# A change to a kernel

A Trainium2 kernel in Tile. Each change is traced through the code before it is run; then its result is given, and at the end why.

## The inputs

From the reference program:

~~~python
D_MODEL = 1024
BATCH = 1
SEQ = 1024
DEPTH = 2
GRID_W = 64
N_HEADS = 16
N_KV_HEADS = 4
HEAD_DIM = D_MODEL // N_HEADS
GROUP = N_HEADS // N_KV_HEADS
Q_BLOCK = 128
ROPE_THETA = 10000.0
ATTN_QKV = N_HEADS * HEAD_DIM + 2 * N_KV_HEADS * HEAD_DIM
GLA_HEADS = 4
GLA_DK = D_MODEL // 2 // GLA_HEADS
GLA_DV = D_MODEL // GLA_HEADS
GLA_QK = GLA_HEADS * GLA_DK
GLA_V = GLA_HEADS * GLA_DV
GATE_RANK = 16
GATE_TAU = 16.0
GLA_CHUNK = 64
GLA_IN = 2 * GLA_QK + 2 * GLA_V + 2 * GATE_RANK
D_FF = 4 * D_MODEL
N_MIXERS = 2
N_ATTN = (DEPTH + 1) // 2
N_GLA = DEPTH // 2
EPS = 1e-6
kernel_name = 'hybrid_gqa_axialrope_bigla_sqrelu'
_drawn_inputs = setup_inputs
def setup_inputs(seed: int = 0) -> dict:
    key = jax.random.key(seed)
    ks = jax.random.split(key, 16)
    nrm = lambda k, shape, fan_in: jax.random.normal(k, shape, jnp.float32) * (fan_in ** -0.5)
    gain = lambda k, shape: 1.0 + 0.05 * jax.random.normal(k, shape, jnp.float32)
    return {
        'x': jax.random.normal(ks[0], (BATCH, SEQ, D_MODEL), jnp.float32),
        'norm_mix': gain(ks[1], (DEPTH, D_MODEL)),
        'norm_mlp': gain(ks[2], (DEPTH, D_MODEL)),
        'attn_w_qkv': nrm(ks[3], (N_ATTN, D_MODEL, ATTN_QKV), D_MODEL),
        'attn_q_norm': gain(ks[4], (N_ATTN, HEAD_DIM)),
        'attn_k_norm': gain(ks[5], (N_ATTN, HEAD_DIM)),
        'attn_w_o': nrm(ks[6], (N_ATTN, N_HEADS * HEAD_DIM, D_MODEL), N_HEADS * HEAD_DIM),
        'gla_w_in': nrm(ks[7], (N_GLA, D_MODEL, GLA_IN), D_MODEL),
        'gla_w_gate_up': nrm(ks[8], (N_GLA, 2, GATE_RANK, GLA_QK), GATE_RANK),
        'gla_b_gate': 0.1 * jax.random.normal(ks[9], (N_GLA, 2, GLA_QK), jnp.float32),
        'gla_out_norm': gain(ks[10], (N_GLA, GLA_DV)),
        'gla_w_o': nrm(ks[11], (N_GLA, GLA_V, D_MODEL), GLA_V),
        'mlp_w_in': nrm(ks[12], (DEPTH, D_MODEL, D_FF), D_MODEL),
        'mlp_w_out': nrm(ks[13], (DEPTH, D_FF, D_MODEL), D_FF),
        'final_norm': gain(ks[14], (D_MODEL,)),
    }
def setup_inputs(seed=0):
    import zlib
    import numpy as np
    out = dict(_drawn_inputs(seed))
    spreads = {}
    factors = {'attn_q_norm': 8.0, 'attn_k_norm': 8.0, 'gla_b_gate': 3.001, 'gla_out_norm': 2.938}
    for name, (base, spread) in spreads.items():
        noise = np.random.default_rng([zlib.crc32(name.encode()), seed]).standard_normal(out[name].shape)
        drawn = base * np.exp(spread * noise) if base else spread * noise
        out[name] = __import__('jax').numpy.asarray(drawn.astype(out[name].dtype))
    for name, factor in factors.items():
        out[name] = (out[name] * factor).astype(out[name].dtype)
    return out
~~~

## The kernel

This version passes the check below. Parts that the changes do not touch are left out, as marked.

~~~python
from contextlib import ExitStack
from functools import partial
from types import SimpleNamespace
import concourse.bass as bass
import concourse.tile as tile
from concourse import mybir
from concourse.masks import make_identity
F32 = mybir.dt.float32
F32R = mybir.dt.float32r
AF = mybir.ActivationFunctionType
ALU = mybir.AluOpType
AX = mybir.AxisListType
PSUM = bass.MemoryType.PSUM
DRAM = bass.MemoryType.DRAM
P = 128
D = 1024
S = 1024
KT = D // P
HN = S // 2
HALF = (slice(0, HN), slice(HN, S))
EPS = 1e-6
FF = 4096
NFT = FF // P
NPAIR = NFT // 2
# ... lines 25 to 30 stand in the diff
    def pool_of(stack, name, bufs=1, side=None):
        return stack.enter_context(tc.tile_pool(name=name, bufs=bufs, side=side, reuse_waits="tile"))
# ... lines 33 to 38 stand in the diff
        dram = top.enter_context(tc.tile_pool(name="dram", bufs=1, space=DRAM))
        nc.scalar.preload_act_table_set("natural_log_exp_and_others")
        colt = const.tile([P, NCOL], F32, name="colt")
        nc.sync.dma_start(out=colt, in_=cols)
        gneg = const.tile([P, NCOL], F32, name="gneg")
        nc.vector.tensor_scalar_mul(gneg, colt, -0.5)
        ident = const.tile([P, P], F32, name="ident")
        make_identity(nc, ident)
        ones_f = const.tile([P, P], F32, name="ones_f")
        nc.vector.memset(ones_f, 1.0)
        ones = const.tile([P, P], F32R, name="ones")
        nc.scalar.copy(out=ones, in_=ones_f)
# ... lines 51 to 56 stand in the diff
            nc.scalar.copy(out=hi, in_=src)
            (leng or nc.vector).tensor_tensor(out=lo, in0=src, in1=hi.bitcast(F32), op=ALU.subtract)
        def load_w(src, pool=None, tag="w", n=D):
            raw = env.raw.tile([P, D], F32, tag="raw", name="raw")
            nc.sync.dma_start(out=raw[:, :n], in_=src)
            pl = pool or wpool
            wh = pl.tile([P, D], F32R, tag=tag + "h", name=tag + "h")
            wl = pl.tile([P, D], F32R, tag=tag + "l", name=tag + "l")
            split(wh[:, :n], wl[:, :n], raw[:, :n])
            return wh, wl
# ... lines 67 to 70 left out
        def proj(tag, w, x, half):
            ps = bank(tag)
            for k in range(KT):
                ks = slice(k * P, k * P + P)
                mm3(ps, w[0][:, ks], w[1][:, ks], x[0][k][half], x[1][k][half], k == 0, k == KT - 1)
            return ps
        def halves(n):
            return [[None, None] for _ in range(n)]
        def newton(x, n, out=None):
            w = x.shape[-1]
            r0 = env.tmp.tile([P, HN], F32, tag="rs_r", name="rs_r")[:, :w]
            nc.scalar.activation(out=r0, in_=x, func=AF.Ln, bias=epst, scale=1.0 / n)
            nc.scalar.activation(out=r0, in_=r0, func=AF.Exp, scale=-0.5)
            t = env.tmp.tile([P, HN], F32, tag="rs_t", name="rs_t")[:, :w]
# ... lines 85 to 89 left out
        class SumSquares:
            def __init__(self, eng):
                self.eng, self.acc = eng, None
            def add(self, part, sq=None):
                sq = sq or env.tmp.tile([P, HN], F32, tag="sq", name="sq", bufs=2)[:, : part.shape[-1]]
                nc.scalar.activation(out=sq, in_=part, func=AF.Square)
                if self.acc is not None:
                    self.eng.tensor_tensor(out=sq, in0=self.acc, in1=sq, op=ALU.add)
                self.acc = sq
            def parts(self, ah=None, al=None):
                ah = ah or env.tmp.tile([P, HN], F32R, tag="sqh", name="sqh")
                al = al or env.tmp.tile([P, HN], F32R, tag="sql", name="sql")
                split(ah, al, self.acc)
                self.acc = ah, al
            def total(self, mat, tag="c"):
                if not isinstance(self.acc, tuple):
                    self.parts()
                ps = bank(tag)
                nc.tensor.matmul(ps, mat, self.acc[0], start=True, stop=False)
                nc.tensor.matmul(ps, mat, self.acc[1], start=False, stop=True)
                return ps
            def rms(self, n, out=None):
                return newton(self.total(ones), n, out)
        def gain_split(h, g, xh, xl, k, half, sums=None):
            xh[k][half] = big.tile([P, HN], F32R, tag="hi", name="xh")
            xl[k][half] = big.tile([P, HN], F32R, tag="lo", name="xl")
            gk = colt[:, g + k : g + k + 1]
            nc.scalar.activation(out=xh[k][half], in_=h, func=AF.Copy, scale=gk)
            if sums:
                sums.add(h)
            nc.vector.scalar_tensor_tensor(out=xl[k][half], in0=h, scalar=gk, in1=xh[k][half].bitcast(F32), op0=ALU.mult, op1=ALU.subtract)
        def by_token(r, half, rt):
            ps = bank("c")
            for i in range(4):
                nc.tensor.transpose(ps[:, i * P : i * P + P], r[:, i * P : i * P + P], ident)
            nc.scalar.activation(out=rt[:, half * 4 : half * 4 + 4], in_=ps.rearrange("p (a b) -> p a b", b=P)[:, :, 0], func=AF.Copy, scale=-0.5)
# ... lines 126 to 132 stand in the diff
            xh, xl, xr = halves(KT), halves(KT), halves(KT)
            rx = pool.tile([P, 2, HN], F32, name="rx")
            rx2 = pool.tile([P, 2, HN], F32, name="rx2")
            rt = const.tile([P, NCH], F32, name="rt")
            xstack = at.enter_context(ExitStack())
            xpool = pool_of(xstack, "xpool", 16)
            wk = [load_w(wqk[8])]
            for half in range(2):
                for k in range(KT):
                    xr[k][half] = xpool.tile([P, HN], F32, tag="xr", name="xr")
                    nc.sync.dma_start(out=xr[k][half], in_=xT[k][:, HALF[half]])
                if half == 0:
                    wk.append(load_w(wqk[9]))
# ... lines 146 to 149 left out
            xsums = [SumSquares(nc.vector) for _ in range(2)]
            wq = [load_w(wqk[i]) for i in range(2)]
            def x_squares(half):
                for k in range(KT):
                    xsums[half].add(xr[k][half], xr[k][half])
                xsums[half].parts(*[pool.tile([P, HN], F32R, tag=f"qo{2 * half + i}", name="xsq") for i in range(2)])
            tabs = pool.tile([P, 2, S], F32, name="tabs")
            nc.sync.dma_start(out=tabs, in_=rope[:, : 2 * S].rearrange("p (a b) -> p a b", a=2))
            def x_norm(half):
                xsums[half].rms(D, rx[:, half])
# ... lines 160 to 164 left out
            xstack.close()
# ... lines 166 to 168 left out
            def load_v(i):
                wvv.append(load_w(wv[i]))
            hooks += [lambda: None] * 3 + [partial(load_v, i) for i in range(2)]
            apool = pool_of(right, "apool", side="right")
            va = apool.tile([P, NCH, 2, 3, 64], F32R, name="va")
            vb = apool.tile([P, NCH, 2, 3, 64], F32R, name="vb")
            kp = pool_of(right, "kp", 2, side="right")
            qps = [pool_of(right, "qp", 1, side="right")]
            sp = pool_of(right, "sp", 2, side="right")
            kst, q1, q2, mx = {}, {}, {}, {}
            def load_k(g):
                a = kp.tile([P, S], F32R, tag="k1", name="k1")
                b = kp.tile([65, S], F32R, tag="k2", name="k2")
                rows = slice(g * 32, g * 32 + 32)
# ... lines 183 to 188 left out
            def load_q(h):
# ... lines 190 to 192 left out
                src, rows = q_dram[h // 4], slice((h % 4) * 32, (h % 4) * 32 + 32)
# ... lines 194 to 213 left out
            blk_f = pool.tile([P, HN], F32, tag="t2", name="blk_f")[:, :P]
            nc.sync.dma_start(out=blk_f, in_=rope[:, 2 * S :])
            nc.scalar.copy(out=blk, in_=blk_f)
            def qk_tile(t, w=None):
                w = w or [load_w(wqk[2 * t]), load_w(wqk[2 * t + 1])]
                ga, gb = (C_KA, C_KB) if t == 4 else (C_QA, C_QB)
                for half in range(2):
# ... lines 221 to 224 left out
                    sums = SumSquares(nc.vector)
# ... lines 226 to 238 left out
            def products(half, a, b):
                cc, ss = tabs[:, 0, HALF[half]], tabs[:, 1, HALF[half]]
                out = []
                for i, (u, v, op) in enumerate(((a, b, ALU.subtract), (b, a, ALU.add))):
                    t1 = pool.tile([P, HN], F32, tag=f"t1{i}", name="t1", bufs=2)
                    t2 = pool.tile([P, HN], F32, tag="t2", name="t2")
# ... lines 245 to 249 left out
            def rotate(t, half, sums, ab, out):
                sl = HALF[half]
# ... lines 252 to 279 left out
                    vft = env.tmp.tile([P, HN], F32, tag="sq", name="vf", bufs=2)
# ... lines 281 to 296 left out
            oh, ol = halves(KT), halves(KT)
# ... lines 298 to 300 left out
            def scores(h, half, c):
                g, cs, sl = h // 4, slice(c * P, c * P + P), HALF[half]
                ps = bank("a")
                nc.tensor.matmul(ps, kst[g][0][:, cs], q1[h][:, sl], start=True, stop=False)
                nc.tensor.matmul(ps, kst[g][1][:, cs], q2[h][:, sl], start=False, stop=True)
                p = pp.tile([P, HN], F32, tag="p", name="p", bufs=3)
                phh = pp.tile([P, HN], F32R, tag="ph", name="ph")
# ... lines 308 to 314 left out
                (nc.vector if c % 2 == 0 else nc.gpsimd).tensor_tensor(out=pll, in0=p, in1=phh.bitcast(F32), op=ALU.subtract)
                queue.append((h, half, c, phh, pll))
            def values():
                h, half, c, phh, pll = queue.pop(0)
                g = h // 4
                if c == 0:
                    out_bank[0] = bank("c")
                po = out_bank[0]
                two = slice(g % 2, g % 2 + 2)
# ... lines 324 to 327 left out
                if h % 2 == 0:
                    oh[h // 2][half] = big.tile([P, HN], F32R, tag="hi", name="oh")
                    ol[h // 2][half] = big.tile([P, HN], F32R, tag="lo", name="ol")
                dst_h, dst_l = oh[h // 2][half], ol[h // 2][half]
                r0 = env.tmp.tile([P, HN], F32, tag="rs_r", name="r0")
                tt = env.tmp.tile([P, HN], F32, tag="rs_t", name="tt")
                top_, bot = slice(0, 64), slice(64, P)
# ... lines 335 to 342 left out
                src = r0
                if rows != orow:
                    nc.scalar.copy(out=tt[rows], in_=r0[orow])
                    src = tt
                nc.vector.tensor_tensor(out=dst_l[rows], in0=src[rows], in1=dst_h[rows].bitcast(F32), op=ALU.subtract)
            out_bank = [None]
            unit = 16
            for step in range(256):
                h = step // 16
                scores(h, step // 8 % 2, step % 8)
                while unit < min(256, step + LEAD):
# ... lines 354 to 356 left out
                            load_k(n // 4)
                        load_q(n)
                    max_step(n, i)
                    if i == 15:
                        max_end(n)
# ... lines 362 to 367 stand in the diff
        h_dram = dram.tile([KT, P, S], F32, name="h_dram")
        def mm_into(ps, parts, start):
            for i, (wh, wl, xh, xl) in enumerate(parts):
                nc.tensor.matmul(ps, wh, xh, start=start and i == 0, stop=False, skip_group_check=not start)
                nc.tensor.matmul(ps, wh, xl, start=False, stop=False, skip_group_check=not start)
                nc.tensor.matmul(ps, wl, xh, start=False, stop=i == len(parts) - 1, skip_group_check=not start)
        class Weights:
            def __init__(self, block, pool):
                self.block, self.pool = block, pool
                self.raw = {}
                for rc in ("11", "12", "21", "22"):
                    self.load(rc)
# ... lines 380 to 388 stand in the diff
                    nc.vector.tensor_tensor(out=a11, in0=a22, in1=a11, op=ALU.subtract)
# ... lines 390 to 395 stand in the diff
                split(wh, wl, src)
                return wh, wl
        def relu_sq(t, src):
            nc.scalar.activation(out=t, in_=src, func=AF.Relu)
            nc.scalar.activation(out=t, in_=t, func=AF.Square)
        B11, B21, B22, T1, T2, T3, T4 = range(7)
        RIGHT = {"P1": B11, "P2": B21, "P3": B22, "P4": T4, "P5": T1, "P6": T2, "P7": T3}
        def mlp_in(win, x, hx, hid, hid_dram):
            blocks = win.rearrange("(j i a) p (b n) -> j a b p i n", i=2, a=2, b=2)
            ngr = NPAIR // 2
            weights, factors, alpha, beta, tiles = {}, {}, {}, {}, {}
            def begin(g):
                if g < ngr:
# ... lines 409 to 414 stand in the diff
                pl = hx if g < 2 and nm == "s1" else hid
                return pl.tile([P, HN], F32, tag="hx", name=nm)
            def run(g, p):
                wh, wl = factors.pop((g, p))
                xs = x[RIGHT[p]]
                if p == "P1":
                    alpha[g] = [bank("a") for _ in range(2)]
                if p in ("P2", "P5"):
                    beta[g] = [bank("b") for _ in range(2)]
                for i in range(2):
                    ps = (alpha if p in ("P1", "P6", "P7", "P4") else beta)[g][i]
                    parts = []
                    for k in range(4):
                        ks = slice(i * HN + k * P, i * HN + k * P + P)
                        parts.append((wh[:, ks], wl[:, ks], xs[0][k], xs[1][k]))
                    mm_into(ps, parts, p in ("P1", "P2", "P5"))
                    t = tiles.setdefault((g, i), {})
                    if p in ("P1", "P6", "P5"):
                        nm = {"P1": "s1", "P6": "s2", "P5": "s5"}[p]
                        t[nm] = tile_of(g, nm)
                        nc.scalar.copy(out=t[nm], in_=ps)
                    elif p in ("P2", "P7", "P3"):
                        c = t[{"P2": "s1", "P7": "s5", "P3": "s2"}[p]]
                        nc.vector.tensor_tensor(out=c, in0=ps, in1=c, op=ALU.add)
                        relu_sq(c, c)
                        if p == "P2":
                            store(g, i, B11, c)
                        elif p == "P7":
                            store(g, i, B22, c)
                        else:
                            h11, h22 = t["s1"], t["s5"]
                            t1 = tile_of(g, "t1")
                            nc.vector.tensor_tensor(out=t1, in0=c, in1=h11, op=ALU.subtract)
                            store(g, i, T1, t1)
                            t["t2"] = t2 = tile_of(g, "t2")
                            nc.vector.tensor_tensor(out=t2, in0=h22, in1=t1, op=ALU.subtract)
                            store(g, i, T2, t2)
                            nc.vector.tensor_tensor(out=c, in0=h22, in1=c, op=ALU.subtract)
                            store(g, i, T3, c)
                    else:
                        c = tile_of(g, "h21")
                        relu_sq(c, ps)
                        store(g, i, B21, c)
# ... lines 458 to 471 stand in the diff
                        weights[g, sub] = Weights(partial(lambda j, r, c: blocks[j, c, r], 2 * g + sub), raw2 if sub else env.raw)
            def load(g, p, sub):
                loads[g, p, sub] = t = hst.tile([P, 2, HN], F32, tag="hst", name="hst")
                j = 4 * g + 2 * sub
                nc.sync.dma_start(out=t, in_=hid_dram[RIGHT[p], j : j + 2].rearrange("i p n -> p i n"))
            def prep(g, p, sub):
                t = loads.pop((g, p, sub))
                w = weights[g, sub].factor(p)
                xs = []
                for i in range(2):
                    hi = big.tile([P, HN], F32R, tag="hi", name="hh")
                    lo = big.tile([P, HN], F32R, tag="lo", name="hl")
                    split(hi, lo, t[:, i])
                    xs.append((hi, lo))
                factors[g, p, sub] = w, xs
            def parts(f, m, sl=slice(0, HN)):
                (wh, wl), xs = f
                out = []
                for i in range(2):
                    ms = slice(i * HN + m * P, i * HN + m * P + P)
                    out.append((wh[:, ms], wl[:, ms], xs[i][0][:, sl], xs[i][1][:, sl]))
                return out
            DST = {"P1": (0, 0), "P2": (0, 0), "P6": (0, 1), "P7": (4, 1), "P4": (4, 0), "P5": (4, 1), "P3": (0, 1)}
            LAST = {"P2": 0, "P4": 0, "P5": 1, "P3": 1}
            def run(g, p, sub):
                if p == "P1" and sub == 0:
                    alpha[g] = [bank("a") for _ in range(4)]
                if p in ("P2", "P5") and sub == 0:
                    beta[g] = [bank("b" if m < 2 else "c") for m in range(4)]
                chain = (alpha if p in ("P1", "P6", "P7", "P4") else beta)[g]
                start = p in ("P1", "P2", "P5")
                row, half = DST[p]
# ... lines 504 to 509 stand in the diff
                        return
                    for q in range(2):
# ... lines 512 to 522 stand in the diff
                            done(row + m, half)
            steps = [(g, p, sub) for g in range(ngr) for p in ("P1", "P2", "P6", "P7", "P4", "P5", "P3") for sub in range(2)]
            return steps, begin, load, prep, run
        class Finish:
            quarters = True
            def __init__(self, ht, pool):
# ... lines 529 to 534 stand in the diff
                per = HN // n
                for k0 in range(0, KT, per):
                    y = self.pool.tile([P, HN], F32, tag="y", name="y", bufs=2)
                    for i in range(per):
                        k = k0 + i
                        h = self.ht[k][half][:, sl]
                        if eng is nc.vector:
                            eng.scalar_tensor_tensor(out=y[:, i * n : i * n + n], in0=h, scalar=gneg[:, C_FIN + k : C_FIN + k + 1], in1=ro, op0=ALU.mult, op1=ALU.mult)
                            continue
                        nc.scalar.activation(out=h, in_=h, func=AF.Copy, scale=gneg[:, C_FIN + k : C_FIN + k + 1])
                        eng.tensor_tensor(out=y[:, i * n : i * n + n], in0=h, in1=ro, op=ALU.mult)
                    o = slice(half * HN + sl.start, half * HN + sl.stop)
                    nc.sync.dma_start(out=yT[k0 : k0 + per, :, o].rearrange("a p n -> p a n"), in_=y.rearrange("p (a n) -> p a n", a=per))
            def square(self, m, half, sl):
                sq = self.pool.tile([P, HN // 2], F32, tag="s2", name="sq", bufs=5)
                nc.scalar.activation(out=sq, in_=self.ht[m][half][:, sl], func=AF.Square)
                return sq
            def __call__(self, m, half, sl=None):
# ... lines 553 to 559 stand in the diff
                        s = slice(q * 256, q * 256 + 256)
                        sq = self.square(m, 1, s)
                        if m > 4:
                            nc.gpsimd.tensor_tensor(out=sq, in0=self.seg[q], in1=sq, op=ALU.add)
                        self.seg[q] = sq
                    return
                q = sl.start // 256
                sq = self.square(m, 1, sl)
                if m < 3:
# ... lines 569 to 578 stand in the diff
                self.ht = ht
# ... lines 580 to 596 stand in the diff
                    hp = pool_of(mid, "hp", side="right")
                    scratch = mid.enter_context(ExitStack())
                    env.tmp = pool_of(scratch, "tmpr", side="right")
                    big2 = pool_of(one, "big2", 8)
                    ht = halves(KT)
                    x = [([None] * 4, [None] * 4) for _ in range(7)]
                    r = [None, None]
                    def xsplit(what, k, t, pool):
                        x[what][0][k] = pool.tile([P, HN], F32R, tag="hi", name="xh")
                        x[what][1][k] = pool.tile([P, HN], F32R, tag="lo", name="xl")
                        split(x[what][0][k], x[what][1][k], t)
                    def mid_norm(half, sums):
                        r[half] = sums.rms(D, wpool.tile([P, HN], F32, tag="ro", name="rm", bufs=2))
                    def normed(k, half):
                        t = ht[k][half]
# ... lines 612 to 627 stand in the diff
                            nc.sync.dma_start(out=hm_dram[m][:, HALF[half]], in_=h)
                            for _ in range(2):
# ... lines 630 to 681 stand in the diff
                    for m in range(KT):
                        ht[m][half] = hp.tile([P, HN], F32, name=f"h{m}_{half}")
                done = Finish(ht, pool_of(ph, "fin", side="right")) if last else Next(ht)
                steps, begin, load, prep, run = mlp_out(wout, hid_dram, ht, raw2, hst, done)
                begin(0)
                for st in steps[:2]:
                    load(*st)
                for row, half in ((0, 0), (0, 1), (4, 1), (4, 0)):
                    for m in range(row, row + 4):
                        nc.sync.dma_start(out=ht[m][half], in_=hm_dram[m][:, HALF[half]])
                prep(*steps[0])
                for n, st in enumerate(steps):
                    if n + 2 < len(steps):
                        load(*steps[n + 2])
                    if n + 1 < len(steps):
                        prep(*steps[n + 1])
                    if st[1:] == ("P6", 0):
                        begin(st[0] + 1)
                    run(*st)
# ... lines 701 to 711 stand in the diff
            cm = gc.tile([P, 2 * P], F32, name="cm")
            nc.sync.dma_start(out=cm, in_=cmat)
            mask = cm[:, :P].bitcast(mybir.dt.uint32)
            diag = cm[:, P:]
            zt = gc.tile([98, S], F32R, name="zt")
            rt = gc.tile([P, NCH], F32, name="rt")
            nc.scalar.activation(out=zt[96:98].rearrange("p (a b) -> p a b", b=P), in_=ones_f[96:98, None].to_broadcast([2, NCH, P]), func=AF.Copy)
            def log_sigmoid(ps, out=None):
# ... lines 720 to 725 left out
                nc.vector.scalar_tensor_tensor(out=o, in0=four(ps), scalar=0.0, in1=four(e), op0=ALU.min, op1=ALU.subtract)
                return o
            def in_proj(hd, late=None):
                first = hd == 0
                graw = g2.tile([98, 256], F32, tag="graw", name="graw", bufs=1)
                gt = g2.tile([98, 256], F32R, tag="gt", name="gt", bufs=1)
# ... lines 732 to 734 left out
                nc.vector.tensor_tensor(out=gt[64:98], in0=graw[64:98], in1=gt[64:98].bitcast(F32), op=ALU.subtract)
                kt = g2.tile([P, S], F32, tag="kt", name="kt")
                qt = g2.tile([P, S], F32, tag="qt", name="qt", bufs=1)
                def feat(t, w, half, scale):
                    ps = proj("a" if first else "b", w, x, half)
                    if norms and t is qt:
                        norms.pop(0)()
                    nc.vector.scalar_tensor_tensor(
                        out=t[:, HALF[half]], in0=ps, scalar=-0.5 * scale, in1=rg[half], op0=ALU.mult, op1=ALU.mult)
                wq = load_w(gqk[2 * hd]) if first else None
                wk = load_w(gqk[2 * hd + 1])
# ... lines 746 to 753 left out
                def logits(d, half):
                    ps = bank("c")
                    nc.tensor.matmul(ps, gt[:, d * P : d * P + P], zt[:, HALF[half]], start=True, stop=True)
                    c4 = slice(half * 4, half * 4 + 4)
                    log_sigmoid(ps, lg[:, d, c4, 1:])
                    for c in range(half * 4, half * 4 + 4):
                        nc.vector.tensor_tensor_scan(out=lg[:, d, c, 1:], data0=ones_f, data1=lg[:, d, c, 1:], initial=0.0, op0=ALU.mult, op1=ALU.add)
# ... lines 761 to 764 left out
                    nc.vector.tensor_tensor(out=ex[:, :, c4, 2], in0=lg[:, :, c4, P], in1=lg[:, :, c4, 64], op=ALU.subtract)
# ... lines 766 to 827 left out
            def sweep_back(qt, kt, lg, v):
# ... lines 829 to 845 left out
                def weights(c):
# ... lines 847 to 877 left out
            def gate_out(hd, half, sr, po):
                sl = HALF[half]
                sums = SumSquares(nc.vector)
                for e in range(2):
                    sums.add(po[e])
                r = sums.rms(256)
                for e in range(2):
                    y = env.tmp.tile([P, HN], F32, tag="sq", name="y", bufs=2)
                    nc.vector.scalar_tensor_tensor(out=y, in0=po[e], scalar=gneg[:, C_OUT + e : C_OUT + e + 1], in1=r, op0=ALU.mult, op1=ALU.mult)
                    nc.vector.tensor_tensor(out=y, in0=y, in1=sr[e][:, sl], op=ALU.mult)
                    if hd == 3:
                        k = 2 * hd + e
                        gh[k][half] = big.tile([P, HN], F32R, tag="hi", name="og")
                        gl[k][half] = big.tile([P, HN], F32R, tag="lo", name="og")
                        split(gh[k][half], gl[k][half], y)
                        continue
                    yh = env.tmp.tile([P, HN], F32R, tag="sqh", name="yh")
                    yl = env.tmp.tile([P, HN], F32R, tag="sql", name="yl")
                    split(yh, yl, y)
                    nc.sync.dma_start(out=og_dram[0, 2 * hd + e, :, sl], in_=yh.bitcast(F32))
                    nc.sync.dma_start(out=og_dram[1, 2 * hd + e, :, sl], in_=yl.bitcast(F32))
            def sweep_out(hd, v, sr, qe, am, sb_, kf, ex):
                late, state, sfs = None, [None], {}
                def states(c):
                    st = state[0]
                    if c < NCH - 1:
                        pk = bank("c")
# ... lines 905 to 915 left out
                for half in range(2):
                    po = [bank("a") for _ in range(2)]
                    for ci in range(4):
# ... lines 919 to 923 left out
                        for e in range(2):
                            es = slice(e * P, e * P + P)
# ... lines 926 to 934 left out
            late = None
            gh, gl = halves(KT), halves(KT)
            for hd in range(4):
                qt, kt, lg, v = cur
# ... lines 939 to 944 stand in the diff
                                dst[k][half] = big.tile([P, HN], F32R, tag=tag, name="og")
                                nc.sync.dma_start(out=dst[k][half].bitcast(F32), in_=og_dram[i, k, :, HALF[half]])
                late = sweep_out(hd, v, sr, *core)
# ... lines 948 to 955 stand in the diff
    g = lambda n: np.asarray(inp[n])
    def tiles(w):
        m = w.shape[1] // P
        return f(w.reshape(KT, P, m, P).transpose(2, 1, 0, 3).reshape(m, P, D))
    def moving(w):
        return f(w.reshape(2, 4, P, 256).transpose(0, 2, 1, 3).reshape(2, P, D))
    out = {"xT": f(g("x")[0].T.reshape(KT, P, S))}
# ... lines 963 to 966 left out
    for t in range(4):
        for part in (0, 16):
            cq.append(np.concatenate([(4 * t + j) * 64 + dim + part for j in range(4)]))
    for part in (0, 16):
        cq.append(np.concatenate([1024 + j * 64 + dim + part for j in range(4)]))
    out["wqk"] = tiles(w[:, np.concatenate(cq)])
    out["wv"] = moving(w[:, 1280:])
    out["wo"] = tiles(g("attn_w_o")[0])
    out["win0"] = tiles(g("mlp_w_in")[0])
    out["wout0"] = f(g("mlp_w_out")[0].reshape(NFT, P, D))
# ... lines 977 to 990 left out
    out["gwo"] = tiles(g("gla_w_o")[0])
    out["win1"] = tiles(g("mlp_w_in")[1])
    out["wout1"] = f(g("mlp_w_out")[1].reshape(NFT, P, D))
    cols = np.zeros((P, NCOL), np.float32)
    for c, v in ((C_MIX0, g("norm_mix")[0]), (C_MLP0, g("norm_mlp")[0]), (C_MIX1, g("norm_mix")[1]),
                 (C_MLP1, g("norm_mlp")[1]), (C_FIN, g("final_norm")), (C_OUT, g("gla_out_norm")[0])):
# ... lines 997 to 1005 left out
    blk = np.kron(np.eye(4), np.ones((32, 32)))
# ... lines 1007 to 1011 left out
_OUT = (KT, P, S)
def kernel(**inputs):
# ... lines 1014 to 1020 left out
    for name, a in _layout(inputs).items():
        arrays[f"in_{name}_dram"] = a
        args.append(nc.dram_tensor(f"in_{name}_dram", a.shape, _mybir.dt.from_np(a.dtype), kind="ExternalInput").ap())
    args.append(nc.dram_tensor("out_dram", _OUT, F32, kind="ExternalOutput").ap())
# ... lines 1025 to 1028 left out
~~~

## The check

Each version is built for the chip and then run in the instruction-level simulator with its race detector on. The run must end, and the outputs must be finite and agree with the reference within bounds. A version can fail by a data race, a semaphore race, a deadlock, NaN or inf, wrong values, a read of memory that it has not written, or a refusal by the build. The simulator fills memory that was never written with NaN and refuses most reads of bytes that still belong to an earlier tile. Tile gives a tile its slot at its first write; tiles of one tag take their slots in the order in which the code first writes them, while other ready work may be reordered; a deadlock over slots is found when the kernel is built.

## Change 1, to the kernel above

~~~diff
--- before.py
+++ after.py
@@ -25,6 +25,7 @@
 NCH = S // P
 LEAD = 22
 LAG = 3
+LATER = 150
 C_MIX0, C_MLP0, C_MIX1, C_MLP1, C_FIN, C_QA, C_QB, C_KA, C_KB, C_OUT, NCOL = 0, 8, 16, 24, 32, 40, 41, 42, 43, 44, 46
 def trunk_kernel(tc, xT, wqk, wv, wo, win0, wout0, gqk, gv, gvz, gr, gate, gwo, win1, wout1, cols, rope, cmat, yT):
     nc = tc.nc
@@ -33,6 +34,7 @@
     with ExitStack() as top:
         const = pool_of(top, "const")
         env = SimpleNamespace()
+        wraw = pool_of(top, "wraw", 2)
         wpool = pool_of(top, "wpool", 3)
         big = pool_of(top, "big", 16)
         psum = top.enter_context(tc.tile_pool(name="psum", bufs=1, space=PSUM))
@@ -51,6 +53,12 @@
         epst = const.tile([P, 1], F32, name="epst")
         nc.vector.memset(epst, EPS)
         PS_BUFS = {"a": 4, "b": 2, "c": 2}
+        class Turns:
+            def __init__(self, *pools):
+                self.order, self.n = [p for p, k in pools for _ in range(k)], 0
+            def tile(self, *a, **k):
+                self.n += 1
+                return self.order[(self.n - 1) % len(self.order)].tile(*a, **k)
         def bank(tag):
             return psum.tile([P, HN], F32, tag=tag, name="ps_" + tag, bufs=PS_BUFS[tag])
         def split(hi, lo, src, leng=None):
@@ -126,7 +134,7 @@
         kv_dram = dram.tile([4, P, S], F32, name="kv_dram")
         q_dram = [dram.tile([4, P, S], F32, name=f"q_dram{t}") for t in range(4)]
         with ExitStack() as at:
-            env.raw, env.tmp = pool_of(at, "wraw", 2), pool_of(at, "tmp")
+            env.raw, env.tmp = wraw, pool_of(at, "tmp")
             right = at.enter_context(ExitStack())
             ph0 = at.enter_context(ExitStack())
             pool = pool_of(ph0, "ph0")
@@ -362,6 +370,9 @@
                     unit += 1
                 if len(queue) > LAG:
                     values()
+                if step == 200:
+                    ahead = [load_w(wo[m]) for m in range(3)]
+            begun = [proj("b", ahead[m], (oh, ol), 0) for m in range(2)]
             while queue:
                 values()
             right.close()
@@ -380,9 +391,9 @@
             def load(self, rc):
                 self.raw[rc] = t = self.pool.tile([P, D], F32, tag="raw", name="raw")
                 nc.sync.dma_start(out=t.rearrange("p (i n) -> p i n", i=2), in_=self.block(int(rc[0]) - 1, int(rc[1]) - 1))
-            def factor(self, p):
-                raw = self.raw
-                if p == "P6":
+            def combine(self):
+                if "S1" not in self.raw:
+                    raw = self.raw
                     a11, a12, a21, a22 = (raw.pop(k) for k in ("11", "12", "21", "22"))
                     nc.vector.tensor_tensor(out=a22, in0=a21, in1=a22, op=ALU.add)
                     nc.vector.tensor_tensor(out=a21, in0=a11, in1=a21, op=ALU.subtract)
@@ -390,6 +401,10 @@
                     nc.vector.tensor_tensor(out=a12, in0=a12, in1=a11, op=ALU.subtract)
                     raw.update(S1=a22, S2=a11, S3=a21, S4=a12)
                     self.load("22")
+            def factor(self, p):
+                raw = self.raw
+                if p not in ("P1", "P2"):
+                    self.combine()
                 src = raw[{"P1": "11", "P2": "12", "P3": "S4", "P4": "22", "P5": "S1", "P6": "S2", "P7": "S3"}[p]]
                 wh = wpool.tile([P, D], F32R, tag="wh", name="wh")
                 wl = wpool.tile([P, D], F32R, tag="wl", name="wl")
@@ -409,6 +424,8 @@
                     weights[g] = Weights(lambda r, c: blocks[g, r, c], env.raw)
             def prep(g, p):
                 factors[g, p] = weights[g].factor(p)
+            def combine(g):
+                weights[g].combine()
             def store(g, i, what, t):
                 nc.sync.dma_start(out=hid_dram[what, 2 * g + i], in_=t)
             def tile_of(g, nm):
@@ -458,14 +475,15 @@
                         t4 = tile_of(g, "t4")
                         nc.vector.tensor_tensor(out=t4, in0=c, in1=t["t2"], op=ALU.subtract)
                         store(g, i, T4, t4)
-            rest = ("P6", "P5", "P7", "P3", "P4")
+            rest = ("P5", "P6", "P7", "P3", "P4")
             steps = [(g, p) for g in (0, 1) for p in ("P1", "P2")] + [(g, p) for g in (0, 1) for p in rest]
             steps += [(g, p) for g in range(2, ngr) for p in ("P1", "P2") + rest]
-            return steps, begin, prep, run
+            return steps, begin, prep, run, combine
         def mlp_out(wout, hid_dram, ht, raw2, hst, done):
             blocks = wout.rearrange("(j i a) p (b n) -> j a b p i n", i=2, a=2, b=2)
             ngr = NPAIR // 4
             weights, factors, alpha, beta, loads = {}, {}, {}, {}, {}
+            ends = done.ends
             def begin(g):
                 if g < ngr:
                     for sub in range(2):
@@ -504,6 +522,9 @@
                 def drain(m, sl=slice(0, HN)):
                     h = ht[row + m][half][:, sl]
                     nc.vector.tensor_tensor(out=h, in0=chain[m][:, sl], in1=h, op=ALU.add)
+                def close():
+                    while ends:
+                        ends.pop(0)()
                 f = factors[g, p, sub]
                 if g == ngr - 1 and p == "P3" and done.quarters:
                     if sub == 0:
@@ -512,11 +533,15 @@
                         sl = slice(q * 256, q * 256 + 256)
                         for m in range(4):
                             mm_into(chain[m][:, sl], parts(factors[g, p, 0], m, sl) + parts(f, m, sl), False)
+                            if m == 1:
+                                close()
                             drain(m, sl)
                             done(m, half, sl)
+                    close()
                     return
                 for m in range(4):
                     mm_into(chain[m], parts(f, m), start and sub == 0)
+                    close()
                     if sub:
                         drain(m)
                         if g == ngr - 1 and p in LAST:
@@ -529,6 +554,7 @@
                 self.ht, self.pool, self.late = ht, pool, None
                 self.sums = SumSquares(nc.gpsimd)
                 self.seg = {}
+                self.ends = []
             def norm(self, half, sl, ps, eng):
                 n = sl.stop - sl.start
                 ro = newton(ps, D, wpool.tile([P, HN], F32, tag="ro", name="ro", bufs=2)[:, :n])
@@ -553,7 +579,8 @@
                 if half == 0:
                     self.sums.add(self.ht[m][0])
                     if m == KT - 1:
-                        self.norm(0, slice(0, HN), self.sums.total(ones, "a"), nc.gpsimd)
+                        self.sums.parts()
+                        self.ends.append(lambda: self.norm(0, slice(0, HN), self.sums.total(ones, "a"), nc.gpsimd))
                     return
                 if m >= 4:
                     for q in range(2):
@@ -569,10 +596,12 @@
                     nc.vector.tensor_tensor(out=sq, in0=self.seg[q], in1=sq, op=ALU.add)
                     self.seg[q] = sq
                     return
-                ps = bank("a")[:, :256]
-                nc.tensor.matmul(ps, ones_f, self.seg[q], start=True, stop=False)
-                nc.tensor.matmul(ps, ones_f, sq, start=False, stop=True)
-                self.norm(1, sl, ps, nc.vector)
+                def end():
+                    ps = bank("a")[:, :256]
+                    nc.tensor.matmul(ps, ones_f, self.seg[q], start=True, stop=False)
+                    nc.tensor.matmul(ps, ones_f, sq, start=False, stop=True)
+                    self.norm(1, sl, ps, nc.vector)
+                self.ends.append(end)
         class Next:
             quarters = False
             def __init__(self, ht):
@@ -580,17 +609,18 @@
                 self.x = halves(KT), halves(KT)
                 self.sums = [SumSquares(nc.gpsimd) for _ in range(2)]
                 self.ro = [None, None]
+                self.ends = []
             def __call__(self, m, half, sl=None):
                 h = self.ht[m][half]
                 gain_split(h, C_MIX1, *self.x, m, half, self.sums[half])
                 nc.sync.dma_start(out=h_dram[m][:, HALF[half]], in_=h)
             def norm_of(self, half):
                 self.ro[half] = self.sums[half].rms(D, wpool.tile([P, HN], F32, tag="ro", name="ro", bufs=2))
-        def layer_rest(w, src, o, gcol, win, wout, last):
+        def layer_rest(w, src, o, gcol, win, wout, last, ahead, begun):
             hid_dram = dram.tile([7, NPAIR, P, HN], F32, name=f"hid_dram{last}")
             hm_dram = dram.tile([KT, P, S], F32, name=f"hm_dram{last}")
             with ExitStack() as ph:
-                env.raw = pool_of(ph, "mraw", 6)
+                env.raw = Turns((wraw, 2), (pool_of(ph, "mraw", 4), 4))
                 with ExitStack() as one:
                     hx = pool_of(one, "hx", 4, side="right")
                     mid = one.enter_context(ExitStack())
@@ -612,16 +642,22 @@
                         nc.vector.scalar_tensor_tensor(out=t, in0=t, scalar=gneg[:, gcol + k : gcol + k + 1], in1=r[half], op0=ALU.mult, op1=ALU.mult)
                         return t
                     todo = []
+                    hid_pool = []
+                    steps, begin, prep, run, combine = mlp_in(win, x, hx, SimpleNamespace(tile=lambda *a, **k: hid_pool[0].tile(*a, **k)), hid_dram)
+                    weights_ahead = iter(steps)
                     for half in range(2):
                         sums = SumSquares(nc.vector if half else nc.gpsimd)
                         for m in range(KT):
                             if half and m == 2:
                                 mid_norm(0, first)
                                 todo = list(range(KT))
-                            wm = load_w(w[m])
+                            if ahead:
+                                wm = ahead.pop(0)
+                            else:
+                                wm = load_w(w[m])
                             xr = hx.tile([P, HN], F32, tag="hx", name="xr")
                             nc.sync.dma_start(out=xr, in_=src[m][:, HALF[half]])
-                            ps = proj("b" if m % 4 == 0 else "a", wm, o, half)
+                            ps = begun.pop(0) if begun else proj("b" if m % 4 == 0 else "a", wm, o, half)
                             h = ht[m][half] = hp.tile([P, HN], F32, name=f"h{m}_{half}")
                             nc.vector.tensor_tensor(out=h, in0=ps, in1=xr, op=ALU.add)
                             sums.add(h)
@@ -630,52 +666,55 @@
                                 if todo:
                                     k = todo.pop(0)
                                     xsplit(B11 if k < 4 else B21, k % 4, normed(k, 0), big2)
+                            if half and m == 5:
+                                begin(0)
+                            if half and m == 6:
+                                prep(*next(weights_ahead))
+                                prep(*next(weights_ahead))
+                                combine(0)
                         first = sums
-                    hid_pool = []
-                    steps, begin, prep, run = mlp_in(win, x, hx, SimpleNamespace(tile=lambda *a, **k: hid_pool[0].tile(*a, **k)), hid_dram)
-                    begin(0)
-                    weights_ahead = iter(steps)
-                    prep(*next(weights_ahead))
-                    prep(*next(weights_ahead))
                     mid_norm(1, first)
                     ramp = iter(steps)
                     begin(1)
                     for _ in range(2):
                         run(*next(ramp))
-                    for k in range(4):
-                        b11, b21, b12, b22 = ht[k][0], ht[4 + k][0], normed(k, 1), normed(4 + k, 1)
-                        nc.vector.tensor_tensor(out=b11, in0=b12, in1=b11, op=ALU.subtract)
-                        t2 = env.tmp.tile([P, HN], F32, tag="sq", name="t2", bufs=2)
-                        nc.vector.tensor_tensor(out=t2, in0=b22, in1=b11, op=ALU.subtract)
-                        xsplit(T2, k, t2, big)
-                        nc.vector.tensor_tensor(out=b21, in0=b21, in1=t2, op=ALU.subtract)
                     for _ in range(2):
                         prep(*next(weights_ahead))
+                    for k in range(4):
+                        normed(k, 1)
+                        nc.vector.tensor_tensor(out=ht[k][0], in0=ht[k][1], in1=ht[k][0], op=ALU.subtract)
+                        xsplit(T1, k, ht[k][0], big)
+                    for _ in range(2):
                         run(*next(ramp))
+                    prep(*next(weights_ahead))
                     for k in range(4):
-                        xsplit(T1, k, ht[k][0], big)
-                    for k in range(4):
-                        nc.vector.tensor_tensor(out=ht[k][1], in0=ht[4 + k][1], in1=ht[k][1], op=ALU.subtract)
-                        xsplit(T3, k, ht[k][1], big)
-                    for k in range(4):
-                        xsplit(B22, k, ht[4 + k][1], big)
-                    scratch.close()
-                    big3 = pool_of(one, "big3", 4)
-                    for k in range(4):
-                        xsplit(T4, k, ht[4 + k][0], big3)
+                        t2 = env.tmp.tile([P, HN], F32, tag="sq", name="t2", bufs=2)
+                        nc.vector.tensor_tensor(out=t2, in0=normed(4 + k, 1), in1=ht[k][0], op=ALU.subtract)
+                        xsplit(T2, k, t2, big)
+                        nc.gpsimd.tensor_tensor(out=ht[4 + k][0], in0=ht[4 + k][0], in1=t2, op=ALU.subtract)
+                    prep(*next(weights_ahead))
+                    with tc.high_priority(offset=-LATER):
+                        for k in range(4):
+                            nc.gpsimd.tensor_tensor(out=ht[k][1], in0=ht[4 + k][1], in1=ht[k][1], op=ALU.subtract)
+                            xsplit(T3, k, ht[k][1], big)
+                        for k in range(4):
+                            xsplit(B22, k, ht[4 + k][1], big)
+                        scratch.close()
+                        big3 = pool_of(one, "big3", 4)
+                        for k in range(4):
+                            xsplit(T4, k, ht[4 + k][0], big3)
                     mid.close()
                     hid_pool.append(pool_of(one, "hid", 16, side="right"))
-                    prep(*next(weights_ahead))
                     for g, p in ramp:
-                        ahead = next(weights_ahead, None)
-                        if ahead:
-                            prep(*ahead)
-                        if p == "P6":
+                        nxt = next(weights_ahead, None)
+                        if nxt:
+                            prep(*nxt)
+                        if p == "P5":
                             begin(g + 1) if g else None
                         run(g, p)
                 env.tmp = pool_of(ph, "tmp2", side="right")
+                raw2 = pool_of(ph, "raw2", 6)
                 hst = pool_of(ph, "hst", 3)
-                raw2 = pool_of(ph, "raw2", 6)
                 hp = pool_of(ph, "hacc", side="right")
                 ht = halves(KT)
                 for half in range(2):
@@ -701,11 +740,11 @@
                 if last:
                     return
                 return done.x, done.ro, [partial(done.norm_of, half) for half in range(2)]
-        x, rg, norms = layer_rest(wo, xT, (oh, ol), C_MLP0, win0, wout0, False)
+        x, rg, norms = layer_rest(wo, xT, (oh, ol), C_MLP0, win0, wout0, False, ahead, begun)
         og_dram = dram.tile([2, KT, P, S], F32, name="og_dram")
         with ExitStack() as ph:
             xh, xl = x
-            env.raw, env.tmp = pool_of(ph, "wraw", 2), pool_of(ph, "tmp")
+            env.raw, env.tmp = wraw, pool_of(ph, "tmp")
             g1 = pool_of(ph, "g1")
             gc = pool_of(ph, "gc")
             g2 = pool_of(ph, "g2", 2)
@@ -939,6 +978,7 @@
                 core = sweep_back(qt, kt, lg, v)
                 sr = silu_r(hd)
                 if hd == 3:
+                    ahead = [load_w(gwo[m]) for m in range(3)]
                     for half in range(2):
                         for k in range(6):
                             for i, dst, tag in ((0, gh, "hi"), (1, gl, "lo")):
@@ -948,8 +988,9 @@
                 if hd + 1 < 4:
                     cur = in_proj(hd + 1, late)
                 else:
+                    begun = [proj("b", ahead[m], (gh, gl), 0) for m in range(2)]
                     late()
-        layer_rest(gwo, h_dram, (gh, gl), C_MLP1, win1, wout1, True)
+        layer_rest(gwo, h_dram, (gh, gl), C_MLP1, win1, wout1, True, ahead, begun)
 def _layout(inp):
     import numpy as np
     f = lambda a: np.ascontiguousarray(np.asarray(a, dtype=np.float32))
~~~

### Trace

1. The diff, hunk by hunk.
 - `LATER = 150`, a priority offset.
 - `wraw` becomes a top-level pool, tag "raw", 2 slots of [128,1024] F32.
 - `Turns` deals `tile` calls out over several pools in rotation.
 - Attention: `env.raw = wraw`. At step 200 three `wo` tiles are loaded (tags "wh"/"wl", 3 slots each). `begun` fills two "b" banks before the last `values()`.
 - `Weights.factor` loses its combination step to `combine`, callable early; `combine` still ends in `self.load("22")`.
 - `mlp_in`: `rest` starts with P5 and `combine(g)` is returned.
 - `mlp_out`: `ends`/`close` defer the norms of `Finish`; `Next` gets an empty list.
 - `layer_rest`: `env.raw = Turns((wraw, 2), (mraw, 4))`, ahead/begun, `begin(0)` at half 1 m=5, two preps and `combine(0)` at m=6, reordered T1/T2/T3/T4, some of it on gpsimd. `raw2` and `hst` swap.
 - GLA: `env.raw = wraw`, `gwo` ahead, `begun` before `late()`.

2. Attention hunk. Does `proj("b", ahead[m], (oh, ol), 0)` read only tiles already written? Half 0 of h=15 is steps 240 to 247. With `len(queue) > LAG` and LAG=3, the queue after step 255 holds steps 253 to 255, all half 1. Every `oh[k][0]` has therefore been written in code order. The two "b" banks stay live until m=0 and m=1 of `layer_rest` pop them; the next "b" request there is m=4. The remaining `values()` calls take "c". This closes.

3. GLA `begun`. `gh[k][0]` for k<6 comes from `og_dram`. k=6,7 come from `gate_out(3, 0, ...)`, whose call lies in omitted lines of `sweep_out`; it is not guessed at. The two "b" banks are again the only ones that `begun` holds.

4. Order P5, P6, P7, P3, P4. P5 opens new `beta` banks and copies them to `s5`. P6 adds to `alpha` and copies to `s2`. P7 reads `s5`, giving C22 = P1+P6+P7+P5. P3 adds to `beta` and reads `s2`. P4 adds to `alpha`. Every key is set before it is read, and the sums are the old ones. For g=0,1 `alpha` holds the four "a" banks, and `beta` needs two "b" banks at a time. This closes.

5. The operands: `ht[k][0] = ht[k][1] - ht[k][0]` is T1; `normed(4+k,1) - ht[k][0]` is T2; `ht[4+k][0] - t2` and `ht[4+k][1] - ht[k][1]` are the old T4 source and T3. The gpsimd operations touch SBUF only, which the Trainium skill requires of that engine (PSUM is out of its reach). No wrong value here.

6. The "raw" slots of `layer_rest`, six in all. How many does group 0 hold after the early `combine(0)`? `Weights.__init__` loads "11","12","21","22": four tiles. `combine` works in place and stores `raw.update(S1=a22, S2=a11, S3=a21, S4=a12)`, so all four stay live. `self.load("22")` then adds a fifth tile. Each S tile is read by its own later factor: P5 reads S1, P6 S2, P7 S3, P3 S4. The new "22" lives until P4.

7. Who asks for slots next, and when is one returned? Code order after `combine(0)`: `load_w(w[7])` (raw, freed after its split), `mid_norm(1, first)`, `begin(1)` (four raws), `run` of (0,P1) and (0,P2), then `prep` of (1,P1) and (1,P2), then two runs, and only then `prep` of (0,P5). `steps` still begins (0,P1),(0,P2),(1,P1),(1,P2). With five of six slots held by group 0, group 1 could receive at most "11". Its "12" would have to wait for an S tile.

8. The rotation, by number. Layer 0 calls through `Turns`: half 0, m=3..7 are calls 0 to 4 (m=0..2 come from `ahead`). Half 1, m=0..5 are 5 to 10. `begin(0)` is 11 to 14. w[6] is 15, the reload of "22" is 16, w[7] is 17, and `begin(1)` is 18 to 21. The order list has wraw at residues 0,1 and mraw at 2 to 5.
 - 11 ("11"): residue 5, mraw.
 - 12 ("12"): 0, wraw.
 - 13 ("21"): 1, wraw.
 - 14 ("22"): 2, mraw.
 - 15 (w[6]): 3, mraw. 16 ("22" again): 4, mraw. 17 (w[7]): 5, mraw, which can take w[6]'s slot.
 - 18 (group 1 "11"): 0, wraw.
 Both wraw slots hold group 0's "12" (now S4) and "21" (now S3). Correction to step 7: not even group 1's "11" gets a slot.

9. Could the release happen first through reordering? S3 is released by `split` in `factor("P7")` of group 0, S4 by that of P3. Those splits write `wh`/`wl` from `wpool`, the same tags that `prep(1,"P1")` writes first. Tiles of a tag are first written in code order, so the `wh` of (0,P7) comes after that of (1,P1). The `wh` of (1,P1) reads group 1's "11", whose DMA is the first write of call 18, which waits for S3 or S4. The cycle is: raw(1,"11") → release of S3/S4 → wh(0,P7) or wh(0,P3) → wh(1,P1) → raw(1,"11").

10. Did the former version avoid this? There, combination took place in `factor("P6")` of group 0. Raw tiles were then group 0's four and group 1's first two in six slots of one pool, so (1,P1) and (1,P2) needed nothing from group 0. The reload of "22" came after group 1's four, and (0,P6) needed no new raw tile before freeing S2. The early `combine(0)`, with its reload, and the split into two pools remove that room.

11. `wpool` around m=6: with w[4], w[5], w[6] in the three slots, P1, P2 and w[7] follow in turn, and each earlier reader is an already issued projection. This closes on its own.

12. `Finish.ends`: `self.sums.parts()` precedes the deferred `total`. `close()` empties the list in the next `run`, and the final `close()` follows the last quarter. The closure `end` binds `q`, `sq` and `sl` per call. No fault appears. Space: wraw 2 plus mraw 4 equals the former mraw 6, so nothing grows there.

13. Weighing: values, operands and banks trace clean where printed. The slot cycle of step 9 needs no particular schedule, for it follows from the code order of `wh` and the fixed rotation; even a single six-slot pool would stop at group 1's "12". Forecast: deadlock over the "raw" slots in the first `layer_rest`, found when the kernel is built.

Verdict before the run: it deadlocks (chance of passing: 4 in 100).

### Result

The version deadlocked.

~~~text
DeadlockException: Deadlock detected!
Tile raw_6846 (needed by I-6847, InstDMACopy from kernel.py::393) is waiting for a slot of tag 'raw' (without tag= or offset=, a tile's tag is its name) of pool 'wraw' (bufs=2); all of that tag's slots are held by raw_6733, raw_6735.
Tile raw_6852 (needed by I-6853, InstDMACopy from kernel.py::393) is waiting for a slot of tag 'raw' (without tag= or offset=, a tile's tag is its name) of pool 'mraw' (bufs=4); all of that tag's slots are held by raw_6731, raw_6737, raw_6790, raw_6850.
If the tiles on a line above must be live at the same time, raise bufs= for their tag or give some of them another tag.
  line 1066, in kernel: with _tile.TileContext(nc) as tc:
~~~

## Trying a fix

Steps 8 and 9 found it. `raw_6846` is group 1's "11"; `raw_6733` and `raw_6735` are group 0's "12" and "21". `raw_6852` is group 1's "22"; `mraw` holds group 0's `raw_6731`, `raw_6737`, reload `raw_6790`, and group 1's "21", `raw_6850`. The reload and rotation need repair.

~~~diff
--- before.py
+++ after.py
@@ -401,9 +401,10 @@
                     nc.vector.tensor_tensor(out=a12, in0=a12, in1=a11, op=ALU.subtract)
                     raw.update(S1=a22, S2=a11, S3=a21, S4=a12)
-                    self.load("22")
             def factor(self, p):
                 raw = self.raw
                 if p not in ("P1", "P2"):
                     self.combine()
+                    if "22" not in raw:
+                        self.load("22")
                 src = raw[{"P1": "11", "P2": "12", "P3": "S4", "P4": "22", "P5": "S1", "P6": "S2", "P7": "S3"}[p]]
                 wh = wpool.tile([P, D], F32R, tag="wh", name="wh")
@@ -621,5 +622,5 @@
             hm_dram = dram.tile([KT, P, S], F32, name=f"hm_dram{last}")
             with ExitStack() as ph:
-                env.raw = Turns((wraw, 2), (pool_of(ph, "mraw", 4), 4))
+                env.raw = Turns((wraw, 1), (pool_of(ph, "mraw", 4), 2))
                 with ExitStack() as one:
                     hx = pool_of(one, "hx", 4, side="right")
~~~

Group 0 now takes calls 11 to 14: one slot of `wraw`, three of `mraw`. After w[6] and w[7], group 1's "11" and "12" (17, 18) fit in the fourth `mraw` slot and the second `wraw` slot. Its "21" and "22" follow P5 and P6; the reload, call 21, follows P3 and precedes P4. Space is unchanged. Later groups need at most two `wraw` slots. A fault hidden in the reordered operands or in GLA is the main risk. Chance of passing: 72 in 100.

The patched version passed the check.

The run confirms the smaller reload demand and the new rotation together; neither hunk ran alone, and the patched version was not run on a chip. The patch cures the fault. `combine(0)` stays early, but group 0's second "22" is requested only at (0,P5), and the two-then-four deal becomes one-then-two. Loading w[6] and w[7] before `begin(0)`, with the late reload, would likely fit the old deal.

## Why change 1 failed

The deciding rule, that tiles of one tag are first written in code order, comes from the statement of Tile under "The check". It puts every releasing split of group 0 behind group 1's P1 and P2. Before the change, the single six-slot `mraw` pool held group 0's four tiles and group 1's first two, and the reload of "22" was requested after `begin(1)`.

On a chip. The build stops while the instructions are being ordered, so no program exists and nothing reaches a chip.

The trace in hindsight. The forecast was right. Steps 8 and 9 decided it, and both hold. Step 7's "at most "11"" is false: step 8 corrected it for "11", and the message shows that group 1's "21" did get a slot, in `mraw`. Step 8 stopped at request 18; the later requests of `begin(1)` account for the message's `mraw` line. Step 3 left `gate_out`'s call open because its lines are left out. The patched version leaves the early `begun` projections, the P5-first order and the deferred `ends` as they were, and it passed, which bears out steps 2 to 5 and 12 for the check.

To carry over. When a load or an in-place combination moves earlier, or a pool is split, count the live tiles per pool through the rotation. Check that at least one slot's releasing reader does not depend, directly or through other waits, on the waiting tile's reader, as it does when both write one tag and the releasing reader's write comes later in the code.
